# A change to a kernel

A Trainium2 kernel in Tile. Each change is traced through the code before it is run; then its result is given, and at the end why.

## The inputs

From the reference program:

~~~python
D_MODEL = 2048
BATCH = 1
SEQ = 256
DEPTH = 1
DEC_BATCH = 1
DEC_SEQ = 32
PAST_LEN = 128
CHUNK = 64
Q_BLOCK = 128
N_MEM = 256
EPS = 1e-6
NEG_INF = -1e30
GLA_HEADS = 4
GLA_DK = 128
GLA_DV = 256
GLA_GATE_RANK = 16
GLA_GATE_NORM = 16.0
DIFF_HEADS = 4
DIFF_DH = 64
DIFF_DV = 128
MEM_HEADS = 4
MEM_DH = 128
REL_BUCKETS = 32
REL_MAX_DIST = 128
D_FF = 5504
GLA_QK = GLA_HEADS * GLA_DK
GLA_V = GLA_HEADS * GLA_DV
DIFF_QK = DIFF_HEADS * 2 * DIFF_DH
DIFF_V = DIFF_HEADS * DIFF_DV
MEM_W = MEM_HEADS * MEM_DH
MIX_WIDTH = GLA_V + DIFF_V + MEM_W
SPLITS = (GLA_QK, GLA_QK, GLA_V, GLA_V, GLA_GATE_RANK, DIFF_QK, DIFF_QK, DIFF_V, MEM_W)
IN_WIDTH = GLA_QK * 2 + GLA_V * 2 + GLA_GATE_RANK + DIFF_QK * 2 + DIFF_V + MEM_W
kernel_name = 'hybrid_gla_diffattn_memory_macaron_step'
_first_inputs = setup_inputs
_narrow_inputs = setup_inputs
~~~

The reference program's inputs, by name, type and shape:

~~~text
x_prompt: float32 [1, 256, 2048]
x_sample: float32 [1, 32, 2048]
mem_prompt: float32 [1, 256, 2048]
cache_diff_k: float32 [1, 1, 128, 4, 128]
cache_diff_v: float32 [1, 1, 128, 4, 128]
state_gla: float32 [1, 1, 4, 128, 256]
cache_mem_k: float32 [1, 1, 256, 4, 128]
cache_mem_v: float32 [1, 1, 256, 4, 128]
rel_bias_table: float32 [32, 4]
norm_ffn1: float32 [1, 2048]
w_ffn1_in: float32 [1, 2048, 11008]
w_ffn1_out: float32 [1, 5504, 2048]
norm_mix: float32 [1, 2048]
w_in: float32 [1, 2048, 5136]
w_gla_g2: float32 [1, 16, 512]
b_gla_g: float32 [1, 512]
gla_out_norm: float32 [1, 256]
diff_q_norm: float32 [1, 64]
diff_k_norm: float32 [1, 64]
diff_lambda: float32 [1, 4, 64]
diff_out_norm: float32 [1, 128]
mem_norm: float32 [1, 2048]
w_mem_kv: float32 [1, 2048, 1024]
mem_q_norm: float32 [1, 128]
mem_k_norm: float32 [1, 128]
w_o: float32 [1, 2048, 2048]
norm_ffn2: float32 [1, 2048]
w_ffn2_in: float32 [1, 2048, 11008]
w_ffn2_out: float32 [1, 5504, 2048]
norm_final: float32 [1, 2048]
~~~

## The kernel

This version passes the check below. Parts that the changes do not touch are left out, as marked.

~~~python
import math
from collections import deque
from contextlib import ExitStack
import concourse.bass as bass
import concourse.tile as tile
from concourse import mybir
from concourse.masks import make_identity
from concourse._compat import with_exitstack
F32 = mybir.dt.float32
F32R = mybir.dt.float32r
I32 = mybir.dt.int32
AF = mybir.ActivationFunctionType
ALU = mybir.AluOpType
AX = mybir.AxisListType
PSUM = bass.MemoryType.PSUM
DRAM = bass.MemoryType.DRAM
P = 128
NT = 288
D = 2048
# ... lines 20 to 24 left out
TT = ((0, 128), (128, 128), (256, 32))
ACT_SET = "natural_log_exp_and_others"
C_GQ, C_GK, C_GV, C_GR, C_GLR, C_DQ, C_DK, C_DV, C_MQ = 0, 512, 1024, 2048, 3072, 3088, 3600, 4112, 4624
# ... lines 28 to 39 left out
):
    nc = tc.nc
    pe, dve, act, sp = nc.tensor, nc.vector, nc.scalar, nc.sync
    def pool(name, bufs=1, **kw):
        return ctx.enter_context(tc.tile_pool(name=name, bufs=bufs, **kw))
    const = pool("const")
    wsp = pool("wsp", 5)
# ... lines 47 to 52 left out
    ps2 = pool("ps2", 1, space=PSUM)
    dram = pool("dram", 1, space=DRAM)
    def c4(name):
        return c4p.tile([P, 1024], F32, tag="c4", name=name)
    def s1(name):
        return ps1.tile([P, 512], F32, tag="s1", name=name)
    def s2(name):
        return ps2.tile([P, 2, 512], F32, tag="s2", name=name)
    def sm(name):
        return smp.tile([P, 32], F32, tag="sm", name=name)
    def sq2(name):
        return sqp.tile([P, 2, NT], F32, tag="sq", name=name)
    def mm(out, lhsT, rhs, start=True, stop=True):
        pe.matmul(out, lhsT, rhs, start=start, stop=stop)
    def tr(out, in_):
        k = in_.shape[0]
        pe.transpose(out, in_, ident[:k, :k])
    def tt(out, a, b, op):
        dve.tensor_tensor(out, a, b, op=op)
    def mul(out, a, b):
        dve.tensor_tensor(out, a, b, op=ALU.mult)
    def ts(out, a, s):
        dve.tensor_scalar(out, a, s, None, op0=ALU.mult)
    def stt(out, a, s, b, op0, op1):
        dve.scalar_tensor_tensor(out, a, s, b, op0=op0, op1=op1)
    def split(hi, lo, src):
        act.copy(hi, src)
        tt(lo, src, hi.bitcast(F32), ALU.subtract)
    def gscale(out, src, g):
        act.activation(out, src, AF.Copy, scale=g)
    def gsplit(hi, lo, src, g):
        gscale(hi, src, g)
        stt(lo, src, g, hi.bitcast(F32), ALU.mult, ALU.subtract)
# ... lines 86 to 88 left out
    def add_group(w, r0, nks, cols, nc_):
        for nk in nks:
            chunks.append((w, r0, nk, cols, nc_))
# ... lines 92 to 95 left out
    def add_ffn(wi, wo):
        F = NF * P
        for a, b in HALVES:
            f = a
            while f < b:
                if f + 1 < b:
                    add_group(wi, 0, [4] * 4, [f * P], 256)
                    add_group(wi, 0, [4] * 4, [F + f * P], 256)
                    f += 2
                else:
                    add_group(wi, 0, [4] * 4, [f * P, F + f * P], 128)
# ... lines 107 to 114 stand in the diff
    add_ffn(w_ffn1_in[0], w_ffn1_out[0])
    for kind, c0, g in MIX:
        if kind == "glr":
            add_group(w_in[0], 0, [16], [c0], 16)
        else:
            add_group(w_in[0], 0, [4] * 4, [c0 + g * 256], 256)
# ... lines 121 to 125 left out
    nxt = [0, 0, 0]
    def load_chunk(i):
        w, r0, nk, cols, nc_ = chunks[i]
        t = wsp.tile([P, 1024], F32, tag="ws", name=f"ws{i}")
        n = nc_ * len(cols)
        v = t[:, :nk * n].rearrange("p (k c) -> p k c", c=n)
        for j, c0 in enumerate(cols):
            sp.dma_start(v[:, :, j * nc_:(j + 1) * nc_],
                         w[r0:r0 + nk * P, c0:c0 + nc_].rearrange("(k p) c -> p k c", p=P))
# ... lines 135 to 143 left out
    def loads_to(i):
        while nxt[0] <= min(i, len(chunks) - 1):
            load_chunk(nxt[0])
            nxt[0] += 1
    def splits_to(i):
        while nxt[1] <= min(i, len(chunks) - 1):
            split_chunk(nxt[1])
            nxt[1] += 1
    def consume():
        i = nxt[2]
        nxt[2] += 1
# ... lines 155 to 157 left out
    class Thread:
        def __init__(self, lag):
            self.q, self.lag, self.ready = deque(), lag, 0
        def add(self, fn, mark=None, lag=None, delay=1):
            if not self.q:
                self.ready = max(self.ready, nxt[2] + delay)
            self.q.append((fn, mark, self.lag if lag is None else lag))
        def step(self):
            fn, mark, lag = self.q.popleft()
            fn()
# ... lines 168 to 191 stand in the diff
            t.step()
    def gemm(nchunk, xs, nblk=2):
        ps = psm.tile([P, 2, 512], F32, tag="m", name=f"m{nxt[2]}")
        k = 0
        for ci in range(nchunk):
            nk, (wh, wl) = consume()
            for part in range(2):
                for b in range(nblk):
                    cs = slice(b * P, (b + 1) * P)
                    o = ps[:, b, :NT]
                    for j in range(nk):
                        xh, xl = xs(k + j)
                        if part == 0:
                            mm(o, wh[:, j, cs], xh, ci == 0 and j == 0, False)
                            mm(o, wh[:, j, cs], xl, False, False)
                        else:
                            mm(o, wl[:, j, cs], xh, False, ci == nchunk - 1 and j == nk - 1)
            k += nk
            if ci < nchunk - 1:
                side()
        return ps
    fstack = [None]
    def open_ffn():
        st = ExitStack()
        fstack[0] = (st, st.enter_context(tc.tile_pool(name=f"h{nxt[2]}", bufs=1)),
                     st.enter_context(tc.tile_pool(name=f"ft{nxt[2]}", bufs=1)))
# ... lines 218 to 222 left out
    sp.dma_start(gmem, mem_norm.rearrange("o (r c) -> (o r) c", c=P))
    mems = []
    for j, n in enumerate((1, 3, 4, 4)):
        t = c4(f"mem{j}").rearrange("p (m c) -> p m c", c=512)
        src = mem_prompt[0, :, j * 512:(j + 1) * 512].rearrange("(m p) c -> p m c", p=P)
        if j == 0:
            sp.dma_start(t[:, :, :256], src[:, :, :256])
            loads_to(0)
            sp.dma_start(t[:, :, 256:], src[:, :, 256:])
        else:
# ... lines 233 to 238 stand in the diff
    exp_tables()
    ident = const.tile([P, P], F32, name="ident")
    make_identity(nc, ident)
    ones = const.tile([P, P], F32, name="ones")
    dve.memset(ones, 1.0)
    x_res = const.tile([P, KB, NT], F32, name="x_res")
    uh = const.tile([P, KB, NT], F32R, name="uh")
    ul = const.tile([P, KB, NT], F32R, name="ul")
    acc = const.tile([P, 2, NT], F32, name="acc")
    G = const.tile([P, G_N], F32, name="G")
    dkc = const.tile([P, 4, P], F32, name="dkc")
    dvc = const.tile([P, 512], F32, name="dvc")
    Bx = const.tile([P, 4, 384], F32, name="Bx")
    Bs = const.tile([P, 160], F32, name="Bs")
    lam = const.tile([P, 1], F32, name="lam")
    mkn = ft.tile([P, P], F32, name="mkn")
# ... lines 255 to 260 left out
    def rsq(out, src, n, rows=P, scale=1.0):
        w = src.shape[1]
        v, r, t = (sm(f"rs{k}")[:rows, :w] for k in range(3))
        dve.tensor_scalar(v, src, 1.0 / n, EPS, op0=ALU.mult, op1=ALU.add)
        act.activation(r, v, AF.Ln)
        act.activation(r, r, AF.Exp, scale=-0.5)
        mul(t, v, r)
        stt(t, t, -0.5 * scale, r, ALU.mult, ALU.mult)
        stt(out, t, 1.5 * scale, r, ALU.add, ALU.mult)
    T3 = (0, 128, 160)
    def tok_sums(ps, blocks):
        for t, t0 in enumerate(T3):
            for j, b in enumerate(blocks):
                mm(ps[:, t:t + 1], b[:, t0:t0 + P], ones[:, 0:1], j == 0, j == len(blocks) - 1)
    def diags(r, d):
        d = d.rearrange("p (t c) -> p t c", c=P)
        for t in range(3):
            ts(d[:, t, :], ident, r[:, t:t + 1])
        return d
    def tok_spread(ps, diag):
        for t, t0 in enumerate(T3):
            mm(ps[:, t0:t0 + P], ones, diag[:, t, :])
    fresh = [True]
    def prep_sq(i):
        if fresh[0]:
            act.activation(acc, x_res[:, 2 * i:2 * i + 2, :], AF.Square)
            fresh[0] = False
        else:
            sq = sq2("sq")
            act.activation(sq, x_res[:, 2 * i:2 * i + 2, :], AF.Square)
            tt(acc, acc, sq, ALU.add)
# ... lines 292 to 295 left out
    def later_R(name, tables=True):
        st = {}
        def a():
            if tables:
                exp_tables()
            ps = s1(f"ss_{name}")
            tok_sums(ps, [acc[:, 0, :], acc[:, 1, :]])
            st["r"] = sm(f"r_{name}")
            rsq(st["r"][:, 0:3], ps[:, 0:3], float(D))
            fresh[0] = True
            st["dg"] = diags(st["r"], sq2("dg").rearrange("p a c -> p (a c)")[:, :384])
        def b():
            ps = s1(f"sp_{name}")
            tok_spread(ps, st["dg"])
            R = const.tile([P, NT], F32, tag="R", name=f"R_{name}")
            act.copy(R, ps[:, :NT])
            Rt[0] = R
        t_main.add(a, delay=2)
        t_main.add(b, f"R_{name}")
    def Rb(n):
        return Rt[0].unsqueeze(1).to_broadcast([P, n, NT])
    hp = fstack[0][1]
    mTh = hp.tile([P, 22, NT], F32R, tag="hh", name="mTh").rearrange("p a t -> p (a t)")[:, :4096]
    mTl = hp.tile([P, 22, NT], F32R, tag="hl", name="mTl").rearrange("p a t -> p (a t)")[:, :4096]
    mTh = mTh.rearrange("p (k m) -> p k m", m=256)
    mTl = mTl.rearrange("p (k m) -> p k m", m=256)
    mss = sm("mss")
    mrs = sm("mrs")
    pt = s1("gT")
    tr(pt[:, :16], gmem)
    act.copy(G[:, :16], pt[:, :16])
    def mem_piece(i):
        j, q = divmod(i, 2)
        pv = s1(f"mt{i}").rearrange("p (k m) -> p k m", m=256)
# ... lines 330 to 333 left out
            kb = 2 * i + k
            gsplit(mTh[:, kb, :], mTl[:, kb, :], pv[:, k, :], gcol(G_MEM + kb))
    def mem_squares(j):
        for m in range(2):
            act.activation(mems[j][:, m, :], mems[j][:, m, :], AF.Square, accum_out=mss[:, 4 * m + j:4 * m + j + 1])
    def gains_a():
# ... lines 340 to 352 stand in the diff
        for b in range(2):
            for t, (t0, n) in enumerate(TT):
                c = (2 * o + b) * P
                tr(ps[:, b, t0:t0 + n], xtiles[half, t][:n, c:c + P])
        act.copy(x_res[:, 2 * i:2 * i + 2, :], ps[:, :, :NT])
        prep_u(i, G_F1)
        prep_sq(i)
    mkT_p, mv_p = {}, {}
    def mem_group(g):
        ps = psm.tile([P, 2, 512], F32, tag="m", name=f"mm{g}")
        if g == 0:
            mem_piece(0)
            splits_to(0)
            mem_piece(1)
            splits_to(1)
        for ci in range(8):
            nk, (wh, wl) = consume()
            for part in range(2):
                for m in range(2):
                    ms = slice(m * P, (m + 1) * P)
                    for j in range(nk):
                        k = 2 * ci + j
                        if part == 0:
                            mm(ps[:, m, :], mTh[:, k, ms], wh[:, j, :], k == 0, False)
                            mm(ps[:, m, :], mTl[:, k, ms], wh[:, j, :], False, False)
                        else:
                            mm(ps[:, m, :], mTh[:, k, ms], wl[:, j, :], False, k == 15)
            if g == 0:
                if ci < 6:
# ... lines 382 to 391 stand in the diff
            if ci < 7:
                side()
# ... lines 394 to 407 stand in the diff
        dve.reduce_sum(ks[:, 0:8], s.rearrange("p m (h d) -> p (m h) d", d=P), axis=AX.X)
        rsq(ks[:, 8:16], ks[:, 0:8], 128.0)
    def km_b():
        for j in range(8):
            stt(km8[:, j, :], km8[:, j, :], ks[:, 8 + j:9 + j], mkn, ALU.mult, ALU.mult)
        sp.dma_start(mem_k_prompt[0, 0].rearrange("(m p) h d -> p m (h d)", p=P), km)
    def km_c():
        mkT_p[0] = c4("mkT_p").rearrange("p (h m) -> p h m", m=256)
        for g in range(2):
            pv = s1(f"mkt{g}").rearrange("p (h m) -> p h m", m=256)
            for h in range(2):
# ... lines 419 to 435 stand in the diff
    def lam_a():
        ld = S["ld"] = sq2("ld").rearrange("p a c -> p (a c)")[:, :256]
        sp.dma_start(ld, diff_lambda[0].rearrange("a d -> (a d)").unsqueeze(0).partition_broadcast(P))
        sp.dma_start(gdk, diff_k_norm.partition_broadcast(P))
        sp.dma_start(mats, c_mats[:, 128:672])
    def lam_b():
        l4 = S.pop("ld").rearrange("p (a b d) -> p a b d", a=2, b=2)
        pr = sq2("pr").rearrange("p a c -> p (a c)")[:, :128].rearrange("p (a d) -> p a d", d=64)
        mul(pr, l4[:, :, 0, :], l4[:, :, 1, :])
        lt = S["lt"] = sm("lt")
        dve.reduce_sum(lt[:, 0:2], pr, axis=AX.X)
        act.activation(lt[:, 2:4], lt[:, 0:2], AF.Exp)
        stt(lam, lt[:, 2:3], LAM0, lt[:, 3:4], ALU.add, ALU.subtract)
    def gains_b():
        a = S["grow"] = c4("grow")[:, :P]
        for r, n, src in ((G_MIX, 16, norm_mix), (G_F2, 16, norm_ffn2), (G_FIN, 16, norm_final), (G_BG, 4, b_gla_g),
                          (G_GO, 2, gla_out_norm), (G_DO, 1, diff_out_norm)):
            sp.dma_start(a[r - 33:r - 33 + n, :], src.rearrange("o (r c) -> (o r) c", c=P))
        for c in range(2):
            sp.dma_start(a[G_DQ - 33:G_DQ - 32, c * 64:(c + 1) * 64], diff_q_norm)
    def gains_c():
        pt = s1("gT")
# ... lines 458 to 460 left out
        ts(gcol(G_DO), gcol(G_DO), 1.0 - LAM0)
    def mks_a():
        S["mks"] = view("mks")
        sp.dma_start(S["mks"], cache_mem_k[0, 0].rearrange("(m p) h d -> p m (h d)", p=P))
        S["mv_s"] = view("mv_s")
        sp.dma_start(S["mv_s"], cache_mem_v[0, 0].rearrange("(m p) h d -> p m (h d)", p=P))
    def mks_b(g):
        if g == 0:
            S["mkT_s"] = c4("mkT_s").rearrange("p (h m) -> p h m", m=256)
        pv = s1(f"mks{g}").rearrange("p (h m) -> p h m", m=256)
# ... lines 471 to 474 left out
    def dks_a():
        S["dks"] = c4("dks")
        sp.dma_start(S["dks"][:, :512], cache_diff_k[0, 0].rearrange("p h d -> p (h d)"))
        sp.dma_start(dvc, cache_diff_v[0, 0].rearrange("p h d -> p (h d)"))
    def dks_b():
        pt_ = s1("dkst")
        for h in range(4):
            tr(pt_[:, h * P:(h + 1) * P], S["dks"][:, h * P:(h + 1) * P])
        gscale(dkc.rearrange("p h k -> p (h k)"), pt_, gcol(G_DQ))
    bias_d = dram.tile([4, 384], F32, name="bias_d")
    def bias_a():
        a = S["oh"] = c4("oh")
        sp.dma_start(a[:32, :384], c_onehot)
        sp.dma_start(a[:32, 384:388], rel_bias_table)
        sp.dma_start(a[:, 800:928], c_mats[:, 0:128])
    def bias_b():
        a = S["oh"]
        ps = s1("brow")
# ... lines 493 to 496 left out
    def bias_d_():
        a = S["hank"] = c4("hank").rearrange("p (h c) -> p h c", c=256)
        sp.dma_start(a, bass.AP(bias_d.tensor, bias_d.offset, [[1, P], [384, 4], [1, 256]]))
    def bias_e(g):
        pv = s1(f"bt{g}").rearrange("p (h c) -> p h c", c=256)
        for h in range(2):
            mm(pv[:, h, :], S["oh"][:, 800:928], S["hank"][:, 2 * g + h, :])
        act.copy(Bx[:, 2 * g:2 * g + 2, 128:384], pv)
    def bias_f():
        for h in range(4):
            sp.dma_start(Bs[32 * h:32 * h + 32, :], Bx[0:32, h, 128:288])
    def bias_g():
        dve.memset(Bx[0:64, :, 320:384], NEG)
        dve.tensor_copy(Bx[:, :, 0:128], Bx[:, :, 256:384])
    def wg2_a():
        S["wg2"] = c4("wg2")[:16, :512]
        sp.dma_start(S["wg2"], w_gla_g2[0])
    def s0_a():
        a = S["s0"] = c4("s0_s").rearrange("p (h e) -> p h e", e=256)
        sp.dma_start(a, state_gla[0, 0].rearrange("h d e -> d h e"))
    for f in (lam_a, lam_b, gains_b, gains_c, mks_a, lambda: mks_b(0), lambda: mks_b(1), dks_a, dks_b, bias_a, bias_b, bias_c, bias_d_,
              lambda: bias_e(0), lambda: bias_e(1), bias_f, bias_g):
        t_mem.add(f, lag=4)
    t_mem.add(wg2_a)
    t_mem.add(s0_a, "prep")
    def ffn(tag, mark, g_next, final=False):
        hp, fp = fstack[0][1], fstack[0][2]
        def ft(nm, bufs):
            return fp.tile([P, 2, NT], F32, tag=nm, bufs=bufs, name=f"{nm}_{tag}")
        def u(k):
            return uh[:, k, :], ul[:, k, :]
        for half, (a, b) in enumerate(HALVES):
            hh = hp.tile([P, 22, NT], F32R, tag="hh", name=f"hh{tag}{half}")
            hl = hp.tile([P, 22, NT], F32R, tag="hl", name=f"hl{tag}{half}")
            f = a
            while f < b:
# ... lines 533 to 535 left out
                need(mark)
                gs = ft("gs", 1)[:, :n]
                sg = ft("sg", 2)[:, :n]
                mul(gs, ps[:, :n, :NT], Rb(n))
                act.activation(gs, gs, AF.Silu)
                mul(sg, gs, Rb(n))
                if pair:
                    side()
                    ps = gemm(4, u)
                    up = ps[:, :2, :NT]
                else:
                    up = ps[:, 1:2, :NT]
                hm = ft("hm", 1)[:, :n]
                mul(hm, up, sg)
                split(hh[:, f - a:f - a + n, :], hl[:, f - a:f - a + n, :], hm)
                f += n
                if f == NF:
                    exp_tables()
                side()
# ... lines 555 to 561 stand in the diff
                    else:
                        prep_u(g, g_next)
                        prep_sq(g)
                side()
    ffn("a", "R_ffn1", G_MIX)
    need("prep")
    close_ffn()
    mstack = ExitStack()
    t4p = mstack.enter_context(tc.tile_pool(name="t4p", bufs=8))
    mxp = mstack.enter_context(tc.tile_pool(name="mxp", bufs=1))
    tlp = mstack.enter_context(tc.tile_pool(name="tlp", bufs=2))
    ttp = mstack.enter_context(tc.tile_pool(name="ttp", bufs=3))
    def t4(name, dt=F32):
        return t4p.tile([P, 4, NT], dt, tag="t4", name=name)
    def tL(name):
        return tlp.tile([P, 768], F32, tag="tL", name=name)
    def tT(name):
        return ttp.tile([P, 512], F32, tag="tT", name=name)
    cdh = mxp.tile([P, 8, NT], F32R, name="cdh")
    cdl = mxp.tile([P, 8, NT], F32R, name="cdl")
    aTs = [mxp.tile([P, NT], F32, name=f"aT{i}") for i in range(2)]
# ... lines 583 to 586 left out
    glr = mxp.tile([16, NT], F32, name="glr")
    rsm = mxp.tile([P, 9], F32, name="rsm")
    rsd = mxp.tile([P, 18], F32, name="rsd")
    osum = mxp.tile([P, 18], F32, name="osum")
    M = {}
    MS = 128 ** -0.5
    def head_sums(thread, key, rhs, n, w, out, scale):
        st = {}
        def a(g):
            if g == 0:
                st["sq"] = {}
            sq = st["sq"][g] = sq2("hsq")
            act.activation(sq, M[key][:, 2 * g:2 * g + 2, :], AF.Square)
        def b():
            ps = s1(f"hs_{key}")
            for g in range(2):
                for j in range(2):
                    h = 2 * g + j
                    for t in range(2):
                        c = (t * 4 + h) * w
                        mm(ps[:, c:c + w], st["sq"][g][:, j, t * P:(t + 1) * P], rhs)
                    mm(ps[32 * h:32 * h + 32, 8 * w:9 * w], st["sq"][g][:, j, 256:288], rhs)
# ... lines 609 to 625 stand in the diff
        ps = s2("msc")
# ... lines 627 to 639 stand in the diff
        pt_ = s1("mpT")[:, :256 * n]
        pv = pt_.rearrange("p (b q) -> p b q", b=2)
        for mb in range(2):
            for b in range(n):
                tr(pv[:, mb, b * P:(b + 1) * P], st["p"][:, b, mb * P:(mb + 1) * P])
        pT = tT("mpTs")[:, :256 * n]
        act.copy(pT, pt_)
        st["pT"] = pT.rearrange("p (b q) -> p b q", b=2)
    def mem_c(i):
        pT = M.pop(("mem", i))["pT"]
        ps = s1("mo")
        if i < 4:
            for mb in range(2):
                mm(ps[:, :256], mv_p[:, mb, i * P:(i + 1) * P], pT[:, mb, :], mb == 0, mb == 1)
# ... lines 654 to 661 left out
    def dk_a(t):
        t0, n = TT[t]
        st = M["dkt", t] = {}
        ps = st["ps"] = s1("dkt")
        for h in range(4):
            tr(ps[:n, h * P:(h + 1) * P], M["dk"][:, h, t0:t0 + n])
        sq = tT("dkq")
        act.activation(sq[:n, :], ps[:n, :], AF.Square)
        s = sm("dks")
        dve.reduce_sum(s[:n, 0:8], sq[:n, :].rearrange("p (g d) -> p g d", d=64), axis=AX.X)
        rsq(s[:n, 8:16], s[:n, 0:8], 64.0, rows=n)
        o = st["o"] = tT("dko")
# ... lines 674 to 676 left out
    def dk_b(t):
        t0, n = TT[t]
        o = M.pop(("dkt", t))["o"]
        dst = diff_k_prompt[0, 0, t0:t0 + n] if t < 2 else diff_k_sample[0, 0]
        sp.dma_start(dst.rearrange("p h d -> p (h d)"), o[:n, :])
        pv = s1("dkb").rearrange("p (h k) -> p h k", k=P)
        for h in range(4):
            tr(pv[:, h, :n], o[:n, h * P:(h + 1) * P])
        gscale(M["dk"][:, :, t0:t0 + n], pv[:, :, :n], gcol(G_DQ))
    def dv_a(t):
        t0, n = TT[t]
        if t == 0:
            M["dvt"] = mxp.tile([P, 3, 512], F32, tag="tk", name="dvt")
        ps = s1("dvt")
        for h in range(4):
            tr(ps[:n, h * P:(h + 1) * P], M["dv"][:, h, t0:t0 + n])
        act.copy(M["dvt"][:n, t, :], ps[:n, :])
# ... lines 694 to 745 stand in the diff
        pt_ = s1("daT")
        aT = tT("daTs")
        if i < 4:
            for j in range(3):
                tr(pt_[:, j * P:(j + 1) * P], a[:, j * P:(j + 1) * P])
            act.copy(aT[:, :384], pt_[:, :384])
# ... lines 752 to 757 left out
    def diff_c(i):
        aT = M.pop(("diff", i))["aT"]
        dvt = M["dvt"]
        ps = s1("do").rearrange("p (t d) -> p t d", d=P)
# ... lines 762 to 764 left out
        if i < 4:
            cs = slice(i * P, (i + 1) * P)
# ... lines 767 to 770 left out
        else:
            for h in range(4):
                cs = slice(h * P, (h + 1) * P)
                o = slice(32 * h, 32 * h + 32)
# ... lines 775 to 777 left out
        for t, j in enumerate(js):
            dve.tensor_copy(od[:, j, :], ps[:, t, :])
            act.activation(junk, od[:, j, :], AF.Square, accum_out=osum[:, j:j + 1])
    def od_a():
        od = M["od"]
        rsq(osum[:, 9:18], osum[:, 0:9], 128.0)
        mul(od, od, osum[:, 9:18].unsqueeze(2).to_broadcast([P, 9, P]))
    def od_b(g):
        od = M["od"]
        ps = s1("odt")
        if g < 2:
# ... lines 789 to 791 left out
            hs = slice(2 * g, 2 * g + 2)
# ... lines 793 to 797 left out
    def gla_z(hp_):
        if hp_ == 0:
            M["GB"] = t4("GB")
        ps = s2("gz")
# ... lines 802 to 811 left out
        act.activation(s, s, AF.Exp, scale=-1.0)
    def gla_g2():
        s, gb = M["S"], M["GB"]
        act.activation(s, s, AF.Ln, bias=1.0)
# ... lines 816 to 820 left out
        act.activation(gb, s, AF.Exp, scale=1.0 / 16.0)
# ... lines 822 to 825 left out
    def gla_k1(g):
        s = M["S"][:, 2 * g:2 * g + 2, :]
        e = M["E3", g] = sq2("E3")
        for h in range(2):
            b = s[:, h, 0:256].rearrange("p (c t) -> p c t", t=64)
            tt(e[:, h, 0:256].rearrange("p (c t) -> p c t", t=64),
               b[:, :, 63:64].to_broadcast([P, 4, 64]), b, ALU.subtract)
        tt(e[:, :, 256:288], s[:, :, 287:288].to_broadcast([P, 2, 32]), s[:, :, 256:288], ALU.subtract)
        act.activation(e, e, AF.Exp, scale=1.0 / 16.0)
        act.activation(s, s, AF.Exp, scale=-1.0 / 16.0)
    def gla_k2(g):
        s, k = M["S"][:, 2 * g:2 * g + 2, :], M["gk"][:, 2 * g:2 * g + 2, :]
        mul(s, s, k)
        mul(k, k, M.pop(("E3", g)))
    def gla_kdt(t):
        t0, n = TT[t]
        if t == 0:
            M["kdt"] = mxp.tile([P, 3, 512], F32, tag="tk", name="kdt")
        ps = s1("kdt")
        for h in range(4):
            tr(ps[:n, h * P:(h + 1) * P], M["gk"][:, h, t0:t0 + n])
        act.copy(M["kdt"][:n, t, :], ps[:n, :])
    def gla_v(h):
        raw = M.pop(("gv", h))
        hs = slice(h * 256, (h + 1) * 256)
        ps = s1("gvt")
# ... lines 852 to 856 left out
        ps = s1("gvts")
# ... lines 858 to 860 left out
    def gla_A(h):
        ke, qe = M["S"], M["GB"]
        ps = s1("gA")
        for t, (t0, n) in enumerate(TT):
            mm(ps[:n, t0:t0 + n], ke[:, h, t0:t0 + n], qe[:, h, t0:t0 + n])
        aT = aTs[h % 2]
        for t in range(2):
            ts_ = slice(t * P, (t + 1) * P)
# ... lines 869 to 871 left out
        pe_ = s1("gKe")
        for c in (0, 2):
            mm(pe_[:, 128 * c:128 * c + 256], kdt[0:64, c // 2, h * P:(h + 1) * P],
               gvt[c // 2][0:64, h * 256:(h + 1) * 256])
        st = M["st", h] = c4("st").rearrange("p (c e) -> p c e", e=256)
        act.copy(st[:, 0, :], pe_[:, 0:256])
        act.copy(st[:, 2, :], pe_[:, 256:512])
# ... lines 879 to 889 stand in the diff
        stt(st[:, 3, :], st[:, 2, :], dec[:, h, 3:4], po[:, 256:512], ALU.mult, ALU.add)
        ss = M["ss", h] = tT("gss")
        stt(ss[:, :256], S["s0"][:, h, :], dec[:, h, 4:5], pS[:, :256], ALU.mult, ALU.add)
    def gla_C(h):
        st = M.pop(("st", h))
        aT, qe, gvt, s0 = aTs[h % 2], M["GB"], M["gvt"], S["s0"]
        sp.dma_start(gla_state_prompt[0, 0, h], st[:, 3, :])
        sp.dma_start(gla_state_sample[0, 0, h], M.pop(("ss", h))[:, :256])
        ps = s2("go")
        for b in range(2):
            vs = slice(h * 256 + b * P, h * 256 + (b + 1) * P)
            es = slice(b * P, (b + 1) * P)
# ... lines 902 to 911 left out
        dve.tensor_copy(O, ps[:, :, :NT])
        sq = M["gsq", h] = sq2("gsq")
        act.activation(sq, O, AF.Square)
    def gla_D(h):
        sq = M.pop(("gsq", h))
        ps = s1("gn")
        tok_sums(ps, [sq[:, 0, :], sq[:, 1, :]])
        O = M["O", h // 2][:, 2 * (h % 2):2 * (h % 2) + 2, :]
        mul(O, O, M["sgr"][h // 2][:, 2 * (h % 2):2 * (h % 2) + 2, :])
        r = sm("gr")
        rsq(r[:, 0:3], ps[:, 0:3], 256.0)
        M["gdg", h] = diags(r, tT("gdg")[:, :384])
    def gla_E(h):
        ps = s1("gsp")
# ... lines 926 to 928 left out
        for b in range(2):
            j = 2 * (h % 2) + b
            o = M["O", h // 2][:, j, :]
            stt(o, o, gcol(G_GO + b), ps[:, :NT], ALU.mult, ALU.mult)
        js = slice(2 * (h % 2), 2 * (h % 2) + 2)
# ... lines 934 to 938 left out
    for kind, c0, g in MIX:
        if kind == "glr":
            ps = psm.tile([P, 2, 512], F32, tag="m", name="mglr")
            nk, (wh, wl) = consume()
            for j in range(nk):
                o = ps[:16, 0, :NT]
                mm(o, wh[:, j, :], uh[:, j, :], j == 0, False)
                mm(o, wh[:, j, :], ul[:, j, :], False, False)
                mm(o, wl[:, j, :], uh[:, j, :], False, j == nk - 1)
            mul(glr, ps[:16, 0, :NT], Rt[0][:16, :])
            for f in (lambda: gla_z(0), lambda: gla_z(1), gla_g1, gla_g2):
# ... lines 950 to 958 stand in the diff
        need("R_mix")
        pv = ps[:, :, :NT]
        if kind in ("mq", "dq", "dk", "dv", "gk"):
            if g == 0:
                M[kind] = t4(kind)
# ... lines 964 to 988 stand in the diff
                t_diff.add(lambda k=k: od_b(k), "diff" if k == 2 else None, lag=1)
        elif kind == "gq":
            need("E1")
            raw = sq2("gqraw")
            mul(raw, pv, Rb(2))
            qe = M["GB"][:, 2 * g:2 * g + 2, :]
            stt(qe, raw, 128 ** -0.5, qe, ALU.mult, ALU.mult)
        elif kind == "gv":
            if g == 0:
                need("mem")
                need("diff")
                M["gvt"] = [c4(f"gvt{t}") for t in range(3)]
                for t in range(3):
                    t_gla.add(lambda t=t: gla_kdt(t), lag=1)
            raw = M["gv", g] = sq2("gvraw")
            mul(raw, pv, Rb(2))
            t_gla.add(lambda g=g: gla_v(g), lag=1)
            def f1(g=g):
                gla_A(g)
# ... lines 1008 to 1016 stand in the diff
            if g == 3:
                t_gla.add(lambda: gla_D(3), delay=2)
                t_gla.add(lambda: gla_E(3), "gla")
        side()
    for half in range(2):
        if half == 1:
            need("gla")
        for g in range(8):
            if half == 0:
# ... lines 1026 to 1028 left out
            xs = x_res[:, 2 * g:2 * g + 2, :]
            tt(xs, xs, ps[:, :, :NT], ALU.add)
            if half == 1:
                prep_u(g, G_F2)
                prep_sq(g)
            side()
# ... lines 1035 to 1037 left out
    Y = {}
    last_sq = []
    def final_pair(g):
        if not Y:
            for t in range(3):
                for hf in range(2):
# ... lines 1044 to 1053 stand in the diff
            prep_sq(g)
        hf, c0 = divmod(g * 256, 1024)
        def f():
            ps = s1("yt")
            for t in range(2):
                for b in range(2):
                    tr(ps[:, t * 256 + b * P:t * 256 + (b + 1) * P], xg[:, b, t * P:(t + 1) * P])
            for t in range(2):
                act.copy(Y[t, hf][:, c0:c0 + 256], ps[:, t * 256:(t + 1) * 256])
            ps = s1("yts")
            for b in range(2):
                tr(ps[:, b * P:(b + 1) * P], xg[:, b, 160:288])
            act.copy(Y[2, hf][96:128, c0:c0 + 256], ps[96:128, :256])
        t_main.add(f, f"y{g}", delay=2)
        if g == 6:
            def f7():
                ps = s1("yss0")
                tok_sums(ps, [acc[:, 0, :], acc[:, 1, :]])
                act.copy(yr[:, 4:7], ps[:, 0:3])
            t_main.add(f7)
# ... lines 1074 to 1081 stand in the diff
        rows = slice(0, P) if t < 2 else slice(96, P)
        y = Y[t, hf][rows, :]
        if k % 2 == 0:
            ts(y, y, yr[rows, t:t + 1])
        else:
            gscale(y, y, yr[rows, t:t + 1])
        dst = y_prompt[0, t * P:(t + 1) * P] if t < 2 else y_sample[0]
        sp.dma_start(dst[:, hf * 1024:(hf + 1) * 1024], y)
    close_ffn()
_INS = ['x_prompt', 'x_sample', 'mem_prompt', 'cache_diff_k', 'cache_diff_v', 'state_gla', 'cache_mem_k',
        'cache_mem_v', 'rel_bias_table', 'norm_ffn1', 'w_ffn1_in', 'w_ffn1_out', 'norm_mix', 'w_in', 'w_gla_g2',
        'b_gla_g', 'gla_out_norm', 'diff_q_norm', 'diff_k_norm', 'diff_lambda', 'diff_out_norm', 'mem_norm',
        'w_mem_kv', 'mem_q_norm', 'mem_k_norm', 'w_o', 'norm_ffn2', 'w_ffn2_in', 'w_ffn2_out', 'norm_final']
# ... lines 1095 to 1117 left out
def kernel(**inputs):
# ... lines 1119 to 1126 left out
    for name, a in given + list(zip(("c_mats", "c_onehot"), _consts())):
        arrays[f"in_{name}_dram"] = a
        args.append(nc.dram_tensor(f"in_{name}_dram", a.shape, _mybir.dt.from_np(a.dtype), kind="ExternalInput").ap())
    for i, shape in enumerate(_OUTS):
        args.append(nc.dram_tensor(f"out_{i}_dram", shape, _mybir.dt.float32, kind="ExternalOutput").ap())
# ... lines 1132 to 1136 left out
~~~

## The check

Each version is built for the chip and then run in the instruction-level simulator with its race detector on. The run must end, and the outputs must be finite and agree with the reference within bounds. A version can fail by a data race, a semaphore race, a deadlock, NaN or inf, wrong values, a read of memory that it has not written, or a refusal by the build. The simulator fills memory that was never written with NaN and refuses most reads of bytes that still belong to an earlier tile. Tile gives a tile its slot at its first write; tiles of one tag take their slots in the order in which the code first writes them, while other ready work may be reordered; a deadlock over slots is found when the kernel is built.

## Change 1, to the kernel above

~~~diff
--- before.py
+++ after.py
@@ -107,8 +107,8 @@
                     f += 1
             for g in range(8):
                 add_group(wo, a * P, kparts(b - a), [g * 256], 256)
-    MIX = [(k, c, g) for k, c, n in (("dq", C_DQ, 2), ("dk", C_DK, 2), ("dv", C_DV, 2), ("mq", C_MQ, 2),
-                                     ("gk", C_GK, 2), ("glr", C_GLR, 1), ("gr", C_GR, 4), ("gq", C_GQ, 2),
+    MIX = [(k, c, g) for k, c, n in (("gr", C_GR, 4), ("glr", C_GLR, 1), ("dq", C_DQ, 2), ("dk", C_DK, 2),
+                                     ("dv", C_DV, 2), ("mq", C_MQ, 2), ("gk", C_GK, 2), ("gq", C_GQ, 2),
                                      ("gv", C_GV, 4)) for g in range(n)]
     for g in range(2):
         add_group(w_mem_kv[0], 0, [2] * 8, [g * 512], 512)
@@ -168,24 +168,22 @@
             self.ready = nxt[2] + lag
             if mark:
                 done.add(mark)
-        def pipe(self, stages, n, mark=None, order=None, lag=None):
-            last = n + len(stages) - 2
-            for s in range(last + 1):
-                def f(s=s):
-                    for k in order or reversed(range(len(stages))):
-                        if 0 <= s - k < n:
-                            stages[k](s - k)
-                self.add(f, mark if s == last else None, lag=lag)
+        def pipe(self, steps, n, mark=None, lags=None):
+            rounds = n + max(age for st in steps for _, age in st)
+            for r in range(rounds):
+                for k, st in enumerate(steps):
+                    todo = [(fn, r - age) for fn, age in st if 0 <= r - age < n]
+                    if todo:
+                        self.add(lambda todo=todo: [fn(i) for fn, i in todo], lag=lags[k] if lags else None)
+            if mark:
+                self.add(lambda: None, mark)
     done = set()
     t_main, t_mem, t_diff, t_gla = threads = [Thread(1), Thread(2), Thread(2), Thread(2)]
-    turn = [0]
-    def side():
-        for k in range(len(threads)):
-            t = threads[(turn[0] + k) % len(threads)]
-            if t.q and t.ready <= nxt[2]:
-                turn[0] = (turn[0] + k + 1) % len(threads)
+    def side(most=2):
+        for t in threads:
+            if most and t.q and t.ready <= nxt[2]:
                 t.step()
-                return
+                most -= 1
     def need(mark):
         while mark not in done:
             t = next(t for t in threads if any(x[1] == mark for x in t.q))
@@ -233,6 +231,15 @@
             sp.dma_start(t, src)
         mems.append(t)
         loads_to(n)
+    xtiles = {}
+    def load_x(half, t):
+        t0, n = TT[t]
+        a = c4(f"x{half}{t}")
+        src = x_prompt[0, t0:t0 + n] if t < 2 else x_sample[0]
+        sp.dma_start(a[:n, :], src[:, half * 1024:(half + 1) * 1024])
+        xtiles[half, t] = a
+    load_x(0, 0)
+    load_x(0, 1)
     garow = ft.tile([17, P], F32, name="garow")
     sp.dma_start(garow[0:16, :], norm_ffn1.rearrange("o (r c) -> (o r) c", c=P))
     sp.dma_start(garow[16:17, :], mem_q_norm)
@@ -340,13 +347,6 @@
         pt = s1("gT")
         tr(pt[:, :17], garow)
         act.copy(G[:, 16:33], pt[:, :17])
-    xtiles = {}
-    def load_x(half, t):
-        t0, n = TT[t]
-        a = c4(f"x{half}{t}")
-        src = x_prompt[0, t0:t0 + n] if t < 2 else x_sample[0]
-        sp.dma_start(a[:n, :], src[:, half * 1024:(half + 1) * 1024])
-        xtiles[half, t] = a
     def x_step(i):
         half, o = divmod(i, 4)
         ps = s2(f"xt{i}")
@@ -382,10 +382,10 @@
                     mem_piece(ci + 2)
                 if ci % 2 == 0:
                     mem_squares(ci // 2)
-                for c, h, t in ((0, 0, 0), (0, 0, 1), (0, 0, 2), (2, 1, 0), (4, 1, 1), (6, 1, 2)):
+                for c, h, t in ((0, 0, 2), (2, 1, 0), (4, 1, 1), (6, 1, 2)):
                     if c == ci:
                         load_x(h, t)
-                if ci == 2:
+                if ci == 5:
                     t_main.add(gains_a)
                     for i in range(8):
                         t_main.add(lambda i=i: x_step(i), f"x{i}")
@@ -394,14 +394,16 @@
         return ps
     def view(name):
         return c4(name).rearrange("p (m c) -> p m c", c=512)
-    ps = mem_group(0)
-    dve.reduce_sum(mrs[:, 0:2], mss[:, 0:8].rearrange("p (m j) -> p m j", j=4), axis=AX.X)
-    rsq(mrs[:, 2:4], mrs[:, 0:2], float(D))
+    psk = mem_group(0)
     km = ft.tile([P, 2, 512], F32, tag="km", name="km")
     ks = sm("ks")
-    for m in range(2):
-        ts(km[:, m, :], ps[:, m, :], mrs[:, 2 + m:3 + m])
     km8 = km.rearrange("p m (h d) -> p (m h) d", d=P)
+    def km_0():
+        sp.dma_start(mkn, mem_k_norm.partition_broadcast(P))
+        dve.reduce_sum(mrs[:, 0:2], mss[:, 0:8].rearrange("p (m j) -> p m j", j=4), axis=AX.X)
+        rsq(mrs[:, 2:4], mrs[:, 0:2], float(D))
+        for m in range(2):
+            ts(km[:, m, :], psk[:, m, :], mrs[:, 2 + m:3 + m])
     def km_a():
         s = ft.tile([P, 2, 512], F32, tag="kq", name="kq")
         act.activation(s, km, AF.Square)
@@ -419,17 +421,19 @@
                 for m in range(2):
                     tr(pv[:, h, m * P:(m + 1) * P], km8[:, 4 * m + 2 * g + h, :])
             gscale(mkT_p[0][:, 2 * g:2 * g + 2, :], pv, gcol(G_MQ))
-    t_mem.add(km_a)
-    t_mem.add(km_b)
-    t_mem.add(km_c)
     side()
-    sp.dma_start(mkn, mem_k_norm.partition_broadcast(P))
-    ps = mem_group(1)
+    psv = mem_group(1)
     mv_p = view("mv_p")
-    for m in range(2):
-        ts(mv_p[:, m, :], ps[:, m, :], mrs[:, 2 + m:3 + m])
-    t_mem.add(lambda: sp.dma_start(mem_v_prompt[0, 0].rearrange("(m p) h d -> p m (h d)", p=P), mv_p))
+    def mv_0():
+        for m in range(2):
+            ts(mv_p[:, m, :], psv[:, m, :], mrs[:, 2 + m:3 + m])
+    def mv_1():
+        sp.dma_start(mem_v_prompt[0, 0].rearrange("(m p) h d -> p m (h d)", p=P), mv_p)
     need("x7")
+    km_0()
+    mv_0()
+    for f in (km_a, km_b, km_c, mv_1):
+        t_mem.add(f)
     later_R("ffn1", tables=False)
     side()
     S = {}
@@ -555,7 +559,14 @@
             for g in range(8):
                 ps = gemm(len(kparts(b - a)), lambda k: (hh[:, k, :], hl[:, k, :]))
                 xs = x_res[:, 2 * g:2 * g + 2, :]
-                stt(xs, ps[:, :, :NT], 0.5, xs, ALU.mult, ALU.add)
+                if final and half == 1 and g == 7:
+                    sq = sq2("sql")
+                    last_sq.append(sq)
+                    for j in range(2):
+                        stt(xs[:, j, :], ps[:, j, :NT], 0.5, xs[:, j, :], ALU.mult, ALU.add)
+                        act.activation(sq[:, j, :], xs[:, j, :], AF.Square)
+                else:
+                    stt(xs, ps[:, :, :NT], 0.5, xs, ALU.mult, ALU.add)
                 if half == 1:
                     if final:
                         final_pair(g)
@@ -609,17 +620,6 @@
             rsq(out, ps[:, 0:9 * w], n, scale=scale)
         thread.add(lambda: (a(0), a(1)))
         thread.add(b)
-    def mem_softmax(sv, p, rs):
-        n = sv.shape[1]
-        m = sm("mx")
-        dve.reduce_max(m[:, 0:n], sv, axis=AX.X)
-        stt(m[:, 2:2 + n], m[:, 0:n], -1.0, rs, ALU.mult, ALU.mult)
-        for q in range(n):
-            act.activation(p[:, q, :], sv[:, q, :], AF.Exp, bias=m[:, 2 + q:3 + q], scale=rs[:, q:q + 1],
-                           accum_out=m[:, 4 + q:5 + q])
-        dve.reciprocal(m[:, 6:6 + n], m[:, 4:4 + n])
-        for q in range(n):
-            ts(p[:, q, :], p[:, q, :], m[:, 6 + q:7 + q])
     def mem_a(i):
         st = M["mem", i] = {}
         q = M["mq"]
@@ -627,13 +627,29 @@
         if i < 4:
             for b in range(2):
                 mm(ps[:, b, :256], q[:, i, b * P:(b + 1) * P], mkT_p[0][:, i, :])
-            p = st["p"] = tT("mp")[:, :512].rearrange("p (a m) -> p a m", m=256)
-            mem_softmax(ps[:, :, :256], p, rsm[:, 0:8].rearrange("p (t h) -> p t h", h=4)[:, :, i])
+            st["s"], st["rs"] = ps[:, :, :256], rsm[:, 0:8].rearrange("p (t h) -> p t h", h=4)[:, :, i]
         else:
             for h in range(4):
                 mm(ps[32 * h:32 * h + 32, 0, :256], q[:, h, 256:288], S["mkT_s"][:, h, :])
-            p = st["p"] = tT("mps")[:, :256].rearrange("p (a m) -> p a m", m=256)
-            mem_softmax(ps[:, 0:1, :256], p, rsm[:, 8:9])
+            st["s"], st["rs"] = ps[:, 0:1, :256], rsm[:, 8:9]
+    def mem_e(i):
+        st = M["mem", i]
+        sv, rs = st["s"], st["rs"]
+        n = sv.shape[1]
+        p = st["p"] = tT("mp")[:, :256 * n].rearrange("p (a m) -> p a m", m=256)
+        m = st["m"] = sm("mx")
+        dve.reduce_max(m[:, 0:n], sv, axis=AX.X)
+        stt(m[:, 2:2 + n], m[:, 0:n], -1.0, rs, ALU.mult, ALU.mult)
+        for q in range(n):
+            act.activation(p[:, q, :], sv[:, q, :], AF.Exp, bias=m[:, 2 + q:3 + q], scale=rs[:, q:q + 1],
+                           accum_out=m[:, 4 + q:5 + q])
+    def mem_n(i):
+        st = M["mem", i]
+        m, p = st["m"], st["p"]
+        n = p.shape[1]
+        dve.reciprocal(m[:, 6:6 + n], m[:, 4:4 + n])
+        for q in range(n):
+            ts(p[:, q, :], p[:, q, :], m[:, 6 + q:7 + q])
     def mem_b(i):
         st = M["mem", i]
         n = 2 if i < 4 else 1
@@ -694,52 +710,54 @@
     def dv_out():
         sp.dma_start(diff_v_prompt[0, 0].rearrange("(t p) h d -> p t (h d)", p=P), M["dvt"][:, 0:2, :])
         sp.dma_start(diff_v_sample[0, 0].rearrange("p h d -> p (h d)"), M["dvt"][:32, 2, :])
-    def diff_softmax(L, ps, bias, rs, segs):
-        m = sm("dm")
+    SEG_P, SEG_S = ((0, 128), (128, 384)), ((0, 160),)
+    def diff_a(i):
+        st = M["diff", i] = {}
+        q, k = M["dq"], M["dk"]
+        ps = st["s"] = s2("dsc")
+        for c in range(2):
+            r = slice(64 * c, 64 * c + 64)
+            if i < 4:
+                mm(ps[:, c, 0:128], q[r, i, 0:128], k[r, i, 0:128])
+                mm(ps[:, c, 128:384], q[r, i, 128:256], k[r, i, 0:256])
+                continue
+            for h in range(4):
+                o = slice(32 * h, 32 * h + 32)
+                mm(ps[o, c, 0:128], q[r, h, 256:288], dkc[r, h, :])
+                mm(ps[o, c, 128:160], q[r, h, 256:288], k[r, h, 256:288])
+    def diff_s(i):
+        st = M["diff", i]
+        ps = st["s"]
+        L = st["L"] = tL("dL")[:, :768 if i < 4 else 320].rearrange("p (c k) -> p c k", c=2)
+        m = st["m"] = sm("dm")
+        segs = SEG_P if i < 4 else SEG_S
+        bias = Bx[:, i, :] if i < 4 else Bs
         ns = len(segs)
         mv = m[:, 0:2 * ns].rearrange("p (c s) -> p c s", s=ns)
         for j, (c0, c1) in enumerate(segs):
             for c in range(2):
-                stt(L[:, c, c0:c1], ps[:, c, c0:c1], rs[c][j], bias[:, c0:c1], ALU.mult, ALU.add)
+                k = j * 8 + i * 2 + c if i < 4 else 16 + c
+                stt(L[:, c, c0:c1], ps[:, c, c0:c1], rsd[:, k:k + 1], bias[:, c0:c1], ALU.mult, ALU.add)
             dve.reduce_max(mv[:, :, j:j + 1], L[:, :, c0:c1], axis=AX.X)
         ts(m[:, 4:4 + 2 * ns], m[:, 0:2 * ns], -1.0)
+    def diff_e(i):
+        st = M["diff", i]
+        L, m, segs = st["L"], st["m"], SEG_P if i < 4 else SEG_S
+        ns = len(segs)
         for j, (c0, c1) in enumerate(segs):
             for c in range(2):
                 k = c * ns + j
                 act.activation(L[:, c, c0:c1], L[:, c, c0:c1], AF.Exp, bias=m[:, 4 + k:5 + k],
                                accum_out=m[:, 8 + k:9 + k])
-        return m
-    def diff_mix(L, m, segs):
+    def diff_n(i):
+        st = M["diff", i]
+        L, m, segs = st["L"], st["m"], SEG_P if i < 4 else SEG_S
         ns = len(segs)
         dve.reciprocal(m[:, 12:12 + 2 * ns], m[:, 8:8 + 2 * ns])
         ts(m[:, 12 + ns:12 + 2 * ns], m[:, 12 + ns:12 + 2 * ns], lam[:, 0:1])
         for j, (c0, c1) in enumerate(segs):
             ts(L[:, 1, c0:c1], L[:, 1, c0:c1], m[:, 12 + ns + j:13 + ns + j])
             stt(L[:, 0, c0:c1], L[:, 0, c0:c1], m[:, 12 + j:13 + j], L[:, 1, c0:c1], ALU.mult, ALU.subtract)
-    SEG_P, SEG_S = ((0, 128), (128, 384)), ((0, 160),)
-    def diff_a(i):
-        st = M["diff", i] = {}
-        q, k = M["dq"], M["dk"]
-        ps = s2("dsc")
-        if i < 4:
-            for c in range(2):
-                r = slice(64 * c, 64 * c + 64)
-                mm(ps[:, c, 0:128], q[r, i, 0:128], k[r, i, 0:128])
-                mm(ps[:, c, 128:384], q[r, i, 128:256], k[r, i, 0:256])
-            L = st["L"] = tL("dL").rearrange("p (c k) -> p c k", c=2)
-            rs = [[rsd[:, t * 8 + i * 2 + c:t * 8 + i * 2 + c + 1] for t in range(2)] for c in range(2)]
-            st["m"] = diff_softmax(L, ps, Bx[:, i, :], rs, SEG_P)
-        else:
-            for c in range(2):
-                r = slice(64 * c, 64 * c + 64)
-                for h in range(4):
-                    o = slice(32 * h, 32 * h + 32)
-                    mm(ps[o, c, 0:128], q[r, h, 256:288], dkc[r, h, :])
-                    mm(ps[o, c, 128:160], q[r, h, 256:288], k[r, h, 256:288])
-            L = st["L"] = tL("dLs")[:, :320].rearrange("p (c k) -> p c k", c=2)
-            rs = [[rsd[:, 16 + c:17 + c]] for c in range(2)]
-            st["m"] = diff_softmax(L, ps, Bs, rs, SEG_S)
-        diff_mix(L, st["m"], SEG_P if i < 4 else SEG_S)
     def diff_b(i):
         st = M["diff", i]
         a = st["L"][:, 0, :]
@@ -879,11 +897,11 @@
     def gla_B(h):
         st = M["st", h]
         kdt, gvt = M["kdt"], M["gvt"]
-        po = s1("gKo")
+        pb = s2("gKo")
+        po, pS = pb[:, 0, :], pb[:, 1, :]
         for c in (1, 3):
             mm(po[:, 128 * (c - 1):128 * (c - 1) + 256], kdt[64:128, c // 2, h * P:(h + 1) * P],
                gvt[c // 2][64:128, h * 256:(h + 1) * 256])
-        pS = s1("gKs")
         mm(pS[:, :256], kdt[0:32, 2, h * P:(h + 1) * P], gvt[2][0:32, h * 256:(h + 1) * 256])
         stt(st[:, 1, :], st[:, 0, :], dec[:, h, 1:2], po[:, 0:256], ALU.mult, ALU.add)
         stt(st[:, 2, :], st[:, 1, :], dec[:, h, 2:3], st[:, 2, :], ALU.mult, ALU.add)
@@ -950,9 +968,6 @@
                 t_gla.add(f)
             t_gla.add(gla_g3, "E1")
             t_gla.add(gla_g4)
-            for g in range(2):
-                t_gla.add(lambda g=g: gla_k1(g))
-                t_gla.add(lambda g=g: gla_k2(g))
             side()
             continue
         ps = gemm(4, u)
@@ -964,25 +979,28 @@
             mul(M[kind][:, 2 * g:2 * g + 2, :], pv, Rb(2))
         if kind == "gr":
             if g % 2 == 0:
-                if g == 2:
-                    need("mem")
                 M.setdefault("sgr", []).append(t4("sgr"))
             raw = M["sgr"][g // 2][:, 2 * (g % 2):2 * (g % 2) + 2, :]
             mul(raw, pv, Rb(2))
             act.activation(raw, raw, AF.Silu)
             if g == 3:
                 exp_tables()
+        elif kind == "gk" and g == 1:
+            for j in range(2):
+                t_gla.add(lambda j=j: gla_k1(j))
+                t_gla.add(lambda j=j: gla_k2(j), lag=1)
         elif kind == "mq" and g == 1:
             head_sums(t_mem, "mq", ones[:, 0:1], 128.0, 1, rsm, MS)
-            t_mem.pipe((mem_a, mem_b, mem_c), 5, "mem")
+            t_mem.pipe([[(mem_a, 0), (mem_c, 2), (mem_b, 1), (mem_e, 0)], [(mem_n, 0)]], 5, "mem", lags=(1, 2))
         elif kind == "dq" and g == 1:
             head_sums(t_diff, "dq", bcols, 64.0, 2, rsd, DS)
         elif kind == "dk" and g == 1:
-            t_diff.pipe((dk_a, dk_b), 3)
+            t_diff.pipe([[(dk_b, 1), (dk_a, 0)]], 3)
         elif kind == "dv" and g == 1:
             for t in range(3):
                 t_diff.add(lambda t=t: dv_a(t), lag=1)
-            t_diff.pipe((diff_a, diff_b, diff_c), 5, order=(0, 2, 1), lag=3)
+            t_diff.pipe([[(diff_a, 0), (diff_c, 2), (diff_b, 1), (diff_s, 0)], [(diff_e, 0)], [(diff_n, 0)]], 5,
+                        lags=(1, 1, 1))
             t_diff.add(dv_out, lag=1)
             t_diff.add(od_a)
             for k in range(3):
@@ -1008,9 +1026,9 @@
                 if g:
                     gla_D(g - 1)
             def f2(g=g):
-                gla_B(g)
                 if g:
                     gla_E(g - 1)
+                gla_B(g)
             t_gla.add(f1, lag=1)
             t_gla.add(f2, lag=1)
             t_gla.add(lambda g=g: gla_C(g), lag=1)
@@ -1044,10 +1062,6 @@
                     Y[t, hf] = c4(f"y{t}{hf}")
         xp = x_res[:, 2 * g:2 * g + 2, :]
         xg = fstack[0][2].tile([P, 2, NT], F32, tag="sg", bufs=2, name="xg")
-        if g == 7:
-            sq = sq2("sql")
-            act.activation(sq, xp, AF.Square)
-            last_sq.append(sq)
         for b in range(2):
             ts(xg[:, b, :], xp[:, b, :], gcol(G_FIN + 2 * g + b))
         if g < 7:
@@ -1074,8 +1088,11 @@
     yr = sm("yr")
     ffn("b", "R_ffn2", None, final=True)
     ps = s1("yss")
-    tok_sums(ps, [last_sq[0][:, 0, :], last_sq[0][:, 1, :]])
+    for j in range(2):
+        for t, t0 in enumerate(T3):
+            mm(ps[:, 4 * j + t:4 * j + t + 1], last_sq[0][:, j, t0:t0 + P], ones[:, 0:1])
     tt(yr[:, 8:11], ps[:, 0:3], yr[:, 4:7], ALU.add)
+    tt(yr[:, 8:11], ps[:, 4:7], yr[:, 8:11], ALU.add)
     rsq(yr[:, 0:3], yr[:, 8:11], float(D))
     need("y7")
     for k, (hf, t) in enumerate(((0, 0), (0, 1), (0, 2), (1, 2), (1, 0), (1, 1))):
~~~

### Trace

1. Hunks in order.
- `MIX`: the order becomes gr×4, glr, dq, dk, dv, mq, gk, gq, gv. Touches tag `t4` (8 slots).
- `pipe`, `side`: steps carry ages; up to two threads step per call.
- `load_x` moves up; `x00`, `x01` (tag `c4`) load before `mem_group(0)`. The `x_step` queue starts at `ci == 5`.
- `km_0`, `mv_0`: reads of `psk`, `psv` (pool `psm`, tag `m`) move behind `need("x7")`. `mrs`, `ks` (tag `sm`), `mv_p` (`c4`) and `mkn` are written later.
- `ffn`: `sql` (tag `sq`) is written in two halves.
- Softmax split into `mem_a/e/n` and `diff_a/s/e/n`: `s2` (`ps2`, 1 buf), `s1`, `tT` (3), `tL` (2), `sm`.
- `gla_B`: two `s1` tiles become one `s2`.
- `gla_k1/k2` are queued at gk g=1; `need("mem")` at gr g=2 goes; `gla_E` precedes `gla_B`.
- Tail: six single matmuls into `yss`, columns 0-2 and 4-6.

2. Can `psk` and `psv` both wait for `km_0`? `mem_group(1)` writes `mm1` while `mm0` is live, so `psm` needs two slots. Its `bufs` is left out. `km_0` depends on `mss`, written by `mem_squares` at ci=0,2,4,6, and not on a later `psm` tile. The next `psm` tile is the first FFN `gemm`, after `km_0(); mv_0()`. A third slot is never needed.

3. Early `c4` pressure. `mem0..3`, `x00`, `x01` make six tiles. If a load lacks a slot, it waits on the SP queue for `mem0`. `mem0` is freed by `mem_piece(0)`, `mem_piece(1)` and `mem_squares(0)`. `mem_squares(0)` needs only `mem0`. The `garow` DMA now sits behind these loads, but `gains_a` runs only at ci≥5. Old code already held mem1..3 plus x00, x01, x02 at ci=0. New peak there is the same set. The size of `c4p` is left out.

4. First writes for moved reads. `mrs[:, 2:4]` is written in `km_0` before `mv_0`. `mkn` is loaded in `km_0`; `km_b` follows. `x_step(4)` needs `xtiles[1, 2]`, set at ci=6; `t_main` steps once per `side()`, giving gains_a at ci=6 at the earliest, so the key exists. `prep_u(i, G_F1)` comes after `gains_a` in the same queue. `mss`, `mrs`, `ks` hold three `sm` slots longer; `x_step` takes none, and `rsq` needs three more, as old `km_a` did beside `ks` and `mrs`.

5. Tag `t4`, counted by group. gr gives sgr0, sgr1 (2). `gla_z(0)` gives GB, and `M["S"]` is a four-head array whose allocation is left out; counted as `t4` it makes 4. dq 5, dk 6, dv 7, mq 8, gk 9. Old order reached the same nine, with `need("mem")` before the second sgr, which placed all mq readers ahead of it. Now gk g=0 writes the ninth with `mul(M[kind]..., pv, Rb(2))`, and one of dq, dk, dv, mq must already have all readers placed.
Last readers of dv: `dv_a(0..2)`, queued at dv g=1 with `lag=1`. Between that point and gk's write lie two mq groups and the gk gemm: side calls 1 + 4 + 4 + 3 = 12. `t_diff` backlog: `head_sums` (2 steps, lag 2) from dq g=1 and the dk pipe (4 rounds, lag 2) from dk g=1. The dk pipe takes about 8 chunks, the two dv groups, and the closing `side()` shares a chunk count with no advance. So `dv_a` starts about at mq g=0 and finishes three chunks later. `t_diff` ranks third; `t_main` is empty after R_mix, so with `most=2` it is never starved by `t_mem` alone. dv is free before gk is written.
O tiles in `gla_C` come after `need("mem")`, `need("diff")`.

6. The single `s2` slot. `mem_a` and `mem_e` lie in one step, `diff_a` and `diff_s` in one step, with `diff_c`, `diff_b`, `mem_c`, `mem_b` between them using `s1` only. Writer and last reader are thus adjacent in program order. `gla_B` writes and reads `gKo` within itself; `gla_C`'s `go` follows. `gla_z`'s `gz` body is partly left out; it runs during dq, before either pipe.

7. Row tiles in `gKo`: `po` uses rows 64:128 into bank 0, `pS` rows 0:32 into bank 1. The Trainium skill, PSUM page, forbids different row tiles on one bank at once; these are different banks. In `diff_a`, c=0 and c=1 map to separate banks as before, with the same order of matmuls. Each is a single start/stop matmul.

8. `tL` (2). Round r: `diff_b(r-1)` reads L(r-1) before `diff_s(r)` writes L(r). At most two live. `rsd` index `j*8+i*2+c` equals the old `t*8+i*2+c`; i=3, j=1, c=1 gives 15, sample gives 16, 17. Width 768 → 384 per c, 320 → 160.

9. `tT` (3) with both pipes interleaved. Mem round r: `mem_c(r-2)` frees pT(r-2); `mem_b(r-1)` reads p(r-1), which frees it, then writes pT(r-1); `mem_e(r)` writes p(r). Between steps mem holds pT(r-1) and p(r): 2. Diff round: `diff_c(r-2)` frees aT(r-2), `diff_b(r-1)` writes aT(r-1): holds 1. Total 3. At `mem_b(r-1)`: live are aT and the new pT(r-1): 2. At `mem_e(r)`: aT, pT, new p: 3. It fits exactly. The dk pipe needs o plus sq (`dk_b` first frees the older o): 2, and it ends before `dv_a`, hence before the mem pipe is queued at mq g=1. A fourth holder does not appear until `gla` steps, which follow both `need`s.

10. Tag `sq`. `E3` is held from `gla_k1` to `gla_k2`, in one tag with `hsq` pairs and `gqraw`. `gla_k1(0)` does not overlap the two `hsq` of mq: `b` runs two chunks after `a`, before gk g=1 ends. `gqraw` is consumed at once. `sql` is written when `prep_sq(6)`'s tile is already read. `sqp` size is left out.

11. GLA order. `gla_k1` follows `gla_g4` in one queue; `gla_k2` reads both halves of gk, written before queuing; `gla_kdt` follows. `gla_E(g-1)` reads `gdg` from `gla_D(g-1)` in `f1`; `gss` then follows. With `aTs` outside `tT`, two are live.

12. Activation tables: Silu now comes first, `exp_tables()` at g=3; the Trainium skill, ScalarE page, says the back end places a load before any activation that needs one. `need("R_mix")` precedes the first `mul`.

13. Tail. Each matmul has start and stop, columns disjoint; a start clears bits, not data. `tt` reads one PSUM input each. `last_sq` is defined before `ffn("b")` runs. Sum equals the old accumulated pair.

14. No printed line yields a certain fault. Riskiest are the exact fit of `tT` and the ninth `t4` tile, closed by `(mem_c, 2), (mem_b, 1)` preceding `(mem_e, 0)` and by `t_diff.add(lambda t=t: dv_a(t), lag=1)`. A slot deadlock remains possible through pool sizes left out. The forecast is a pass.

Verdict before the run: it passes the check (chance of passing: 62 in 100).

### Result

The version deadlocked.

~~~text
DeadlockException: Deadlock detected!
Tile gk_10921 (needed by I-10922, InstTensorTensor from kernel.py::73) is waiting for a slot of tag 't4' of pool 't4p' (bufs=8); all of that tag's slots are held by GB_9586, S_9720, dk_9970, dq_9687, mq_10563, od_10812, sgr_9125, sgr_9372.
Tile ws344_10997 (needed by I-10998, InstDMACopy from kernel.py::133) is waiting for a slot of tag 'ws' of pool 'wsp' (bufs=5); all of that tag's slots are held by ws339_10736, ws340_10776, ws341_10835, ws342_10891, ws343_10930.
Tile dsc_10969 (needed by I-10970, InstMatmult from kernel.py::66) is waiting for a slot of tag 's2' of pool 'ps2' (bufs=1); all of that tag's slots are held by msc_10960.
If the tiles on a line above must be live at the same time, raise bufs= for their tag or give some of them another tag.
  line 1149, in kernel: with _tile.TileContext(nc) as tc:
~~~

## Trying a fix

The first line of the message is the fault: `gk` finds all eight `t4` slots held by GB, S, dk, dq, mq, od, sgr and sgr. Step 5 counted dv as the slot to be freed; dv is indeed gone, but `od`, missing from that count, has taken its place. With `od` begun, `diff_a` still needs dq and dk, and `mem_a` still needs mq, so gk is a ninth live tile. The new `MIX` puts both sgr tiles, GB and S before gk, and the cut `need("mem")` no longer places the mq readers first. The `ws` and `dsc` lines likely follow from the stalled gk. A repair must place every mq reader before gk's first write; waiting there keeps the new order, while a wait at gr would name a mark not yet queued.

~~~diff
--- before.py
+++ after.py
@@ -976,4 +976,6 @@
         if kind in ("mq", "dq", "dk", "dv", "gk"):
             if g == 0:
+                if kind == "gk":
+                    need("mem")
                 M[kind] = t4(kind)
             mul(M[kind][:, 2 * g:2 * g + 2, :], pv, Rb(2))
~~~

The `mem` mark is queued at mq g=1, so the wait can end. Afterwards sgr0, sgr1, GB, S, dq, dk, od and gk make eight; both O tiles come after `need("diff")`. Draining mem in one run keeps `tT` at three: aT, pT and p. `s2` stays within one step. The remaining risk lies in later code the deadlock hid, chiefly `sq` and `c4` during gv, whose pool sizes are left out. A pass is more likely than not. Chance of passing: 77 in 100.

The patched version passed the check.

The run confirms that with the wait before gk's first write no deadlock remains and the check passes; the patched version was not run on a chip. The patch cures the fault. "A repair must place every mq reader before gk's first write" is too strong: `need("diff")` there would release dq and dk instead. The wait gives up running the mem pipe beside the gq groups.

## Why change 1 failed

The rule is that, when a new tile of a tag is first written, the tiles of that tag whose remaining readers are held up behind that write must number fewer than its `bufs`. It comes from the slot rule in the check and from the written order that `tc.manual_schedule()` keeps on each engine. Before the change gk was written ahead of glr and gr, so GB, S and both `sgr` were not yet held, and `need("mem")` released mq before the second `sgr`.

On a chip. The build stops while the instructions are being ordered, so no program exists and nothing reaches a chip.

The trace in hindsight. Step 5 found the right tag and the right write, then closed on "dv is free before gk is written". That was true, but the step assumed that the freed slot stayed empty, and never asked where `M["od"]` lives or when it is first written.

The allocation is left out, yet `to_broadcast([P, 9, P])` in `od_a` gives 1152 columns, exactly 4 × 288. The step made that kind of inference for `M["S"]`. Counted by hand, `t_diff` gets 11 steps between the end of dv and the gk write: three are `dv_a`, then three per round, so `(diff_c, 2)` first fires in step 10.

"Old order reached the same nine" undercounts: there are ten with `od`.

"The closing `side()` shares a chunk count with no advance" holds only against the queuing just before it, which is why 12 calls give 11 steps; the last inner `side()` is one `consume()` earlier.

Step 4's "hold three `sm` slots longer" is false for `mrs` and `ks`: a tile takes its slot at its first write, which for them is in `km_0` and `km_a`, so only `mss` is held longer. The failure does not turn on it.

Step 14 repeated the error: it called the ninth `t4` tile closed by the queuing of `dv_a`, but with `od` written first two releases were needed before gk, not one. The patched version supplies the second by placing the mq readers ahead of gk.

To carry over. When a reordering brings a tag to its `bufs` limit, step the deferred queues up to the critical first write and list every tile written meanwhile, not only the one released. A tile of matching size whose pool is not visible has to be counted as a possible holder.
